# A change to a kernel

A Trainium2 kernel in Tile for eight cores. Each change is traced through the code before it is run; then its result is given, and at the end why.

## The inputs

From the reference program:

~~~python
D_MODEL = 1024
BATCH = 1
SEQ = 512
DEPTH = 2
HEAD_DIM = 64
N_EVEN = (DEPTH + 1) // 2
N_ODD = DEPTH // 2
NORM_EPS = 1e-6
D_FF = ((8 * D_MODEL // 3 + 255) // 256) * 256
POOL_WINDOWS = (2, 4, 8, 16)
POOL_GROUPS = len(POOL_WINDOWS)
POOL_WIDTH = D_MODEL // 4
POOL_GC = POOL_WIDTH // POOL_GROUPS
ATTN_Q_HEADS = (3 * D_MODEL // 4) // HEAD_DIM
ATTN_KV_HEADS = ATTN_Q_HEADS // 3
GQA_GROUP = ATTN_Q_HEADS // ATTN_KV_HEADS
WINDOW = 128
ATTN_BLOCK = 128
ROPE_THETA = 10000.0
EVEN_IN = POOL_WIDTH + (ATTN_Q_HEADS + 2 * ATTN_KV_HEADS) * HEAD_DIM
EVEN_MIX = POOL_WIDTH + ATTN_Q_HEADS * HEAD_DIM
CONV_CH = D_MODEL // 2
CONV_K = 31
SSM_INNER = D_MODEL
SSM_HEAD_DIM = 64
SSM_HEADS = SSM_INNER // SSM_HEAD_DIM
SSM_GROUPS = 4
SSM_STATE = 128
SSM_CONV = 4
SSM_CHUNK = 128
SSM_XBC = SSM_INNER + 2 * SSM_GROUPS * SSM_STATE
ODD_IN = 2 * CONV_CH + SSM_INNER + SSM_XBC + 2 * SSM_HEADS
ODD_MIX = CONV_CH + SSM_INNER
~~~

The reference program's inputs, by name, type and shape, before any split over the cores:

~~~text
x: bfloat16 [1, 512, 1024]
norm_w: bfloat16 [2, 6, 1024]
ffn_w_gate: bfloat16 [2, 2, 1024, 2816]
ffn_w_up: bfloat16 [2, 2, 1024, 2816]
ffn_w_down: bfloat16 [2, 2, 2816, 1024]
ev_w_in: bfloat16 [1, 1024, 1536]
ev_pool_w: bfloat16 [1, 4, 64, 64]
ev_pool_scale: bfloat16 [1, 256]
ev_sink: bfloat16 [1, 12]
ev_w_out: bfloat16 [1, 1024, 1024]
od_w_in: bfloat16 [1, 1024, 4128]
cv_dw_w: bfloat16 [1, 31, 512]
cv_dw_b: bfloat16 [1, 512]
cv_ln_g: bfloat16 [1, 512]
cv_ln_b: bfloat16 [1, 512]
ssm_conv_w: bfloat16 [1, 4, 2048]
ssm_conv_b: bfloat16 [1, 2048]
ssm_A_log: bfloat16 [1, 2, 16]
ssm_dt_bias: bfloat16 [1, 2, 16]
ssm_D: bfloat16 [1, 16]
ssm_norm_w: bfloat16 [1, 1024]
od_w_out: bfloat16 [1, 1536, 1024]
~~~

## The kernel

This version passes the check below. Parts that the changes do not touch are left out, as marked.

~~~python
import numpy as np
import concourse.bass as bass
from concourse import mybir
BF = mybir.dt.bfloat16
F32 = mybir.dt.float32
I32 = mybir.dt.int32
AF = mybir.ActivationFunctionType
OP = mybir.AluOpType
AX = mybir.AxisListType
GROUPS = [list(range(8))]
P = 128
D = 1024
# ... lines 13 to 15 left out
def input_shard_spec():
    every = ("core_a", "core_b", "hbm")
    pair = ("core_a", "core_b")
    return {
# ... lines 20 to 26 left out
        "cv_dw_b": (None, every),
        "ssm_A_log": (None, None, every),
        "ssm_dt_bias": (None, None, every),
        "ssm_D": (None, every),
    }
def _own_tokens(b, par):
    r = np.arange(8)[:, None]
    i = np.arange(16)[None, :]
    return (b * 256 + 32 * r + 16 * par + i).reshape(-1)
def _tables():
    t = {}
    inv = 1.0 / (10000.0 ** (np.arange(0, 64, 2, dtype=np.float32) / 64.0))
    ang = np.arange(512, dtype=np.float32)[:, None] * inv[None, :].astype(np.float32)
    cos = np.tile(np.cos(ang).T, (4, 1)).astype(np.float32)
    sin = np.tile(np.sin(ang).T, (4, 1)).astype(np.float32)
    t["kcs"] = np.stack([cos, sin], 1)
    q = np.zeros((2, P, 2, 2, P), np.float32)
    mask = np.zeros((2, P, 2, 384), np.float32)
    for par in range(2):
        for b in range(2):
            tok = _own_tokens(b, par)
            q[par, :, b, 0] = cos[:, tok] * 0.125
            q[par, :, b, 1] = sin[:, tok] * 0.125
            keys = 128 * b + np.arange(384)
            mask[par, :, b] = np.where(np.abs(tok[:, None] - keys[None]) <= 128, 0.0, NEG)
    t["qcs"] = q
    t["mask"] = mask
    rot = np.zeros((P, P), np.float32)
    for base in (0, 64):
        for i in range(32):
            rot[base + 32 + i, base + i] = -1.0
            rot[base + i, base + 32 + i] = 1.0
    t["rot"] = rot
    pm = np.zeros((4, 2, P, 2, 3, P), np.float32)
    for g, w in enumerate((2, 4, 8, 16)):
        full = np.zeros((512, 512), np.float32)
        for tt in range(512):
            lo, hi = max(tt - w // 2, 0), min(tt + w - w // 2, 512)
            full[lo:hi, tt] = 1.0 / (hi - lo)
            full[tt, tt] -= 1.0
        for par in range(2):
            for b in range(2):
                cols = full[128 * b:128 * b + 384][:, _own_tokens(b, par)]
                pm[g, par, :, b] = cols.reshape(3, P, P).transpose(1, 0, 2)
    t["pm"] = pm
    k = np.arange(P)
# ... lines 73 to 78 stand in the diff
    import contextlib
    with contextlib.ExitStack() as es:
        _body(tc, ins, outs, es)
def _body(tc, ins, outs, es):
    import contextlib
    nc = tc.nc
    V, A, G, T, SY = nc.vector, nc.scalar, nc.gpsimd, nc.tensor, nc.sync
    out = outs[0]
    import ml_dtypes
    tabs = _tables()
    def inline(name, arr, dt):
        a = arr.astype(ml_dtypes.bfloat16) if dt == BF else arr.astype(np.float32)
        return nc.inline_tensor(np.ascontiguousarray(a), name="tab_" + name)
    pid = nc.sync.partition_id()
    par = pid % 2
    grp = pid // 2
    ppar = nc.tensor.partition_id() % 2
    W = es.enter_context(tc.sbuf_pool(name="w", bufs=1))
    EV = contextlib.ExitStack()
    X = es.enter_context(tc.sbuf_pool(name="x", bufs=2))
    TMP = es.enter_context(tc.sbuf_pool(name="tmp", bufs=2))
    E_ = EV.enter_context(tc.sbuf_pool(name="even", bufs=1))
    cur = [W]
    PGU = es.enter_context(tc.psum_pool(name="pgu", bufs=3))
    PDN = es.enter_context(tc.psum_pool(name="pdn", bufs=3))
    PSM = es.enter_context(tc.psum_pool(name="psm", bufs=2))
    def wtile(shape, dt, name):
        return cur[0].tile(shape, dt, name=name, tag=name)
    def load(name, shape, dt, src, eng=SY):
        t = wtile(shape, dt, name)
        eng.dma_start(out=t[:], in_=src)
# ... lines 110 to 217 stand in the diff
            inc = cc.remote_dma_broadcast_einops(dst, src, remote_sem=recv, rearrange=pattern)
            cc.wait_inc(recv, inc, acquire=[dst])
    def allgather(dst, src, pattern, stream):
        with tc.collective(replica_groups=GROUPS, shared_outs=[dst], sems=1, stream=stream) as cc:
            (recv,) = cc.sems
            inc = cc.remote_dma_broadcast_einops(dst, src, remote_sem=recv, repeat=pattern)
            cc.wait_inc(recv, inc, acquire=[dst])
# ... lines 225 to 252 stand in the diff
        xw = TMP.tile([P, 8, 32], F32, name="xw", tag="xw")
        V.tensor_tensor(out=xw[:], in0=x[:], in1=bc_t(nwh[:, nidx, :], 32), op=OP.mult)
# ... lines 255 to 263 stand in the diff
        mw = TMP.tile([P, 8, 32], F32, name="mw", tag="mw")
        V.tensor_tensor(out=mw[:], in0=m, in1=bc_t(nwh[:, nidx, :], 32), op=OP.mult)
        r = rstd(sq)
        t = TMP.tile([P, 8, 32], F32, name="t", tag="t")
        V.tensor_tensor(out=t[:], in0=mw[:], in1=bc_j(r[:, 0:32]), op=OP.mult)
# ... lines 269 to 300 stand in the diff
        for r in range(8):
            mm(pm_[:].rearrange("p j t -> p (j t)"), ident[:], rcv[:, r, :], r == 0, r == 7)
        return pm_[:]
# ... lines 304 to 321 stand in the diff
    def rope(o, ps, n, cos, sin, width):
        raw = TMP.tile([P, 256], BF, name="raw", tag="raw")
        A.activation(raw[:n, :width], ps, AF.Copy)
        pr = PSM.tile([P, 256], F32, name="pr", tag="sm")
        mm(pr[:n, :width], rot[:n, :n], raw[:n, :width], True, True)
        t1 = TMP.tile([P, 256], F32, name="t1", tag="t1")
        V.tensor_tensor(out=t1[:n, :width], in0=ps, in1=cos, op=OP.mult)
        t2 = TMP.tile([P, 256], F32, name="t2", tag="t2")
        V.tensor_tensor(out=t2[:n, :width], in0=pr[:n, :width], in1=sin, op=OP.mult)
        V.tensor_tensor(out=o, in0=t1[:n, :width], in1=t2[:n, :width], op=OP.add)
    def even_in(b):
        xb = xn[b]
# ... lines 334 to 340 stand in the diff
        pt = PSM.tile([P, 2, 128], BF, name="vt", tag="sm")
        for i in range(2):
            T.transpose(pt[:, i, :], vu[:, i * 128:i * 128 + 128], ident[:])
        V.tensor_copy(out=VU[:, 2 * b:2 * b + 2, :], in_=pt[:])
        pq = PGU.tile([P, 2, P], F32, name="pq", tag="gu")
        for i, (lo, n) in enumerate(((0, 128), (128, 64))):
            for j in range(8):
                mm(pq[:n, i, :], wq[:, j, lo:lo + n], xb[:, :, j, bass.ds(ppar * 16, 16)], j == 0, j == 7)
        for i, n in enumerate((128, 64)):
            rope(Q[b][i][:], pq[:n, i, :], n, qcs[:n, b, 0, :], qcs[:n, b, 1, :], P)
    def even_attn(b):
        mix = X.tile([P, 2, P], BF, name="mix", tag="mix")
        pp = PSM.tile([P, P], F32, name="pp", tag="sm")
        for kb in range(3):
            mm(pp[:64, :], VU[:, b + kb, 64:128], pm[:, b, kb, :], kb == 0, kb == 2)
        pl = TMP.tile([64, P], BF, name="pl", tag="pl")
        V.tensor_copy(out=pl[:], in_=pp[:64, :])
        py = PSM.tile([P, P], F32, name="py", tag="sm")
        mm(py[:64, :], poolw[:], pl[:], True, True)
        V.tensor_scalar(out=mix[64:128, 1, :], in0=py[:64, :], scalar1=pscf[:], scalar2=None, op0=OP.mult)
        pts = [PDN.tile([P, 3, P], BF, name="pts", tag="dn") for _ in range(3)]
        for h in range(3):
            sc = PGU.tile([P, 384], F32, name="sc", tag="gu")
            lo = 64 * (h % 2)
            mm(sc[:], Q[b][h // 2][lo:lo + 64, :], KT[lo:lo + 64, b * 128:b * 128 + 384], True, False)
            mm(sc[:], ident[:], mask[:, b, :], False, True)
            mx = TMP.tile([P, 1], F32, name="mx", tag="mx")
            V.tensor_reduce(out=mx[:], in_=sc[:], axis=AX.X, op=OP.max)
            ng = TMP.tile([P, 1], F32, name="ng", tag="ng")
            V.tensor_scalar(out=ng[:], in0=mx[:], scalar1=sinkf[:, h:h + 1], scalar2=-1.0, op0=OP.max, op1=OP.mult)
            pr = TMP.tile([P, 384], BF, name="pr", tag="prb")
            dn = TMP.tile([P, 1], F32, name="dnm", tag="dnm")
            A.activation(pr[:], sc[:], AF.Exp, bias=ng[:], accum_out=dn[:])
            es_ = TMP.tile([P, 1], F32, name="es", tag="es")
            A.activation(es_[:], sinkf[:, h:h + 1], AF.Exp, bias=ng[:])
            V.tensor_tensor(out=dn[:], in0=dn[:], in1=es_[:], op=OP.add)
            rd = TMP.tile([P, 1], F32, name="rd", tag="rd")
            V.reciprocal(out=rd[:], in_=dn[:])
            pn = TMP.tile([P, 384], BF, name="pn", tag="pn")
            V.tensor_scalar(out=pn[:], in0=pr[:], scalar1=rd[:], scalar2=None, op0=OP.mult)
            for kb in range(3):
                T.transpose(pts[kb][:, h, :], pn[:, kb * 128:kb * 128 + 128], ident[:])
        po = PSM.tile([P, 3, P], F32, name="po", tag="sm")
        for kb in range(3):
            pt = TMP.tile([P, 3, P], BF, name="pt", tag="pt")
            if kb == 1:
                A.activation(pt[:], pts[kb][:], AF.Copy)
            else:
                V.tensor_copy(out=pt[:], in_=pts[kb][:])
            mm(po[:64], VU[:, b + kb, 0:64], pt[:], kb == 0, kb == 2)
        V.tensor_copy(out=mix[0:64, 0, :], in_=po[:64, 0, :])
# ... lines 392 to 398 stand in the diff
                for c in range(2):
                    mm(ps[:, jj, :], wov[:, c, 4 * jq + jj, :], mix[:, c, :], c == 0, c == 1)
            o = snd[:, :, 4 * jq:4 * jq + 4, :].rearrange("p s j t -> p j s t")
            i = ps[:].rearrange("p j (s t) -> p j s t", s=8)
            if jq:
                V.tensor_copy(out=o, in_=i)
            else:
                A.activation(o, i, AF.Copy)
        rcv = X.tile([P, 8, 8, 16], BF, name="esrcv", tag=f"esrcv{b}", bufs=1)
        alltoall(rcv[:].rearrange("p r j t -> p r (j t)"), snd[:].rearrange("p s j t -> p s (j t)"), "R p S f -> S p R f", f"s{b}")
        pm_ = PSM.tile([P, 8, 2, 16], F32, name="esum", tag="sm")
        for q in range(2):
            for g in range(4):
                mm(pm_[:, :, q, :], ident[:], rcv[:, 2 * g + q, :, :], g == 0, g == 3)
# ... lines 413 to 434 stand in the diff
    T.transpose(pt[:, 32:48], dwr[:], ident[:16, :16])
    T.transpose(pt[:, 48:80], vrow[:], ident[:32, :32])
# ... lines 437 to 459 stand in the diff
    V.memset(GT[:], 0.0)
    XP = wtile([P, 3, 516], BF, "XP")
    V.memset(XP[:], 0.0)
    ZS = wtile([P, 512], BF, "ZS")
    dtr = wtile([P, 4, 4], F32, "dtr")
    def odd_in(b):
        xb = xn[b]
        ps = PGU.tile([P, 2, 256], F32, name="oab", tag="gu")
        for i, w in enumerate((wab, wz)):
            for j in range(8):
                mm(ps[:, i, :], w[:, j, :], xb[:, :, j, :], j == 0, j == 7)
        th = TMP.tile([64, 256], BF, name="th", tag="th")
        A.activation(th[:], ps[64:128, 0, :], AF.Tanh, scale=0.5)
        c0 = 15 + 256 * b
        V.scalar_tensor_tensor(out=GT[0:64, c0:c0 + 256], in0=th[:], scalar=1.0, in1=ps[0:64, 0, :], op0=OP.add, op1=OP.mult)
        V.scalar_tensor_tensor(out=GT[64:128, c0 - 1:c0 + 255], in0=th[:], scalar=1.0, in1=ps[0:64, 0, :], op0=OP.add, op1=OP.mult)
        A.activation(ZS[:, b * 256:b * 256 + 256], ps[:, 1, :], AF.Silu)
        for s in range(3):
            p2 = PGU.tile([P, 256], F32, name="oxb", tag="gu")
            for j in range(8):
                mm(p2[:], wxbc[:, j, s, :], xb[:, :, j, :], j == 0, j == 7)
            V.tensor_copy(out=XP[:, s, 2 + b * 256:258 + b * 256], in_=p2[:])
        pd = PSM.tile([P, 2, 4], F32, name="pd", tag="sm")
        pdt = PSM.tile([4, 256], F32, name="pdt", tag="sm")
        for j in range(8):
            mm(pdt[:], wdt[:, j, :], xb[:, :, j, :], j == 0, j == 7)
        dtT = TMP.tile([4, 256], F32, name="dtT", tag="dtT")
        V.tensor_copy(out=dtT[:], in_=pdt[:])
        for i in range(2):
            mm(pd[:, i, :], dtT[:, i * 128:i * 128 + 128], identf[:], True, True)
        V.tensor_tensor(out=dtr[:, 2 * b:2 * b + 2, :], in0=pd[:], in1=dtbf[:].unsqueeze(1).to_broadcast([P, 2, 4]), op=OP.add)
    for b in range(2):
        odd_in(b)
    pc = PDN.tile([P, 512], F32, name="pc", tag="dn")
    for i in range(16):
        mm(pc[:64, :], DW[:, i, :], GT[:, 2 * i:2 * i + 512], i == 0, i == 15)
    cvs = wtile([64, 8, 2, 32], BF, "cvs")
    A.activation(cvs[:].rearrange("p s b t -> p b s t"), pc[:64, :].rearrange("p (b s t) -> p b s t", b=2, s=8), AF.Identity, bias=vec[0:64, 72:73])
    cvr = wtile([64, 8, 64], BF, "cvr")
    alltoall(cvr[:], cvs[:].rearrange("p s b t -> p s (b t)"), "R p S f -> S p R f", "s0")
    XBC = [wtile([P, 512], BF, f"xbc{s}") for s in range(3)]
    for s in range(3):
        ps = PGU.tile([P, 512], F32, name="c4", tag="gu")
        for k in range(4):
            mm(ps[:], CW[:, 4 * s + k, :], XP[:, s, k:k + 512], k == 0, k == 3)
        A.activation(XBC[s][:], ps[:], AF.Silu, bias=vec[:, 12 + s:13 + s])
# ... lines 506 to 511 stand in the diff
    A.activation(ex[:], ab[:], AF.Exp, scale=-1.0)
    ln = t16("ln")
    A.activation(ln[:], ex[:], AF.Ln, bias=1.0)
    dt = t16("dt")
    V.scalar_tensor_tensor(out=dt[:], in0=dtr[:], scalar=0.0, in1=ln[:], op0=OP.max, op1=OP.add)
    av = t16("av")
    V.tensor_tensor(out=av[:], in0=dt[:], in1=aneg[:].rearrange("p d h -> p (d h)").unsqueeze(1).to_broadcast([P, 4, 4]), op=OP.mult)
    ahi = t16("ahi", BF)
    V.tensor_copy(out=ahi[:], in_=av[:])
    alo = t16("alo", BF)
    V.tensor_tensor(out=alo[:], in0=av[:], in1=ahi[:], op=OP.subtract)
    nhi = t16("nhi", BF)
    V.tensor_scalar(out=nhi[:], in0=ahi[:], scalar1=-1.0, scalar2=None, op0=OP.mult)
    nlo = t16("nlo", BF)
    V.tensor_scalar(out=nlo[:], in0=alo[:], scalar1=-1.0, scalar2=None, op0=OP.mult)
    pa = PSM.tile([P, 2, 4, 4], F32, name="pa", tag="sm")
    mm(pa[:, 0].rearrange("p c k -> p (c k)"), onesf[:], av[:].rearrange("p c k -> p (c k)"), True, True)
    for d in range(2):
        mm(pa[:, 1, :, 2 * d:2 * d + 2], tri[:, d, :], av[:, :, 2 * d:2 * d + 2], True, True)
    tot = t16("tot")
    V.tensor_copy(out=tot[:], in_=pa[:, 0])
    dec = t16("dec")
    V.tensor_tensor(out=dec[:], in0=tot[:], in1=pa[:, 1], op=OP.subtract)
    A.activation(dec[:], dec[:], AF.Exp)
    V.tensor_tensor(out=dec[:], in0=dec[:], in1=dt[:], op=OP.mult)
    cdk = t16("cdk")
    A.activation(cdk[:], tot[:], AF.Exp)
    ptx = PDN.tile([P, 4, P], BF, name="ptx", tag="dn")
    ptb = PDN.tile([P, 4, P], BF, name="ptb", tag="dn")
    for c in range(4):
        T.transpose(ptx[:, c, :], xT[:, c * 128:c * 128 + 128], ident[:])
        T.transpose(ptb[:, c, :], BT[:, c * 128:c * 128 + 128], ident[:])
    Btok = wtile([P, 4, P], BF, "Btok")
    A.activation(Btok[:], ptb[:], AF.Copy)
# ... lines 546 to 548 left out
    for d in range(2):
        V.tensor_tensor(out=Xdt[:, d], in0=xv4, in1=dt[:, :, 2 * d:2 * d + 2].unsqueeze(3).to_broadcast([P, 4, 2, 64]), op=OP.mult)
        V.tensor_tensor(out=Xst[:, :, d], in0=xv4, in1=dec[:, :, 2 * d:2 * d + 2].unsqueeze(3).to_broadcast([P, 4, 2, 64]), op=OP.mult)
    pcb = PDN.tile([P, 4, P], F32, name="pcb", tag="dn")
    for c in range(4):
        mm(pcb[:, c, :], BT[:, c * 128:c * 128 + 128], CT[:, c * 128:c * 128 + 128], True, True)
    CBT = wtile([P, 4, P], BF, "CBT")
    A.activation(CBT[:], pcb[:], AF.Copy)
    pst = [PDN.tile([P, 2, 2, P], F32, name="pst", tag="dn") for _ in range(2)]
# ... lines 558 to 561 left out
    for d in range(2):
# ... lines 563 to 571 left out
        lo = 1 if d == 0 else 0
        V.tensor_copy(out=prevb[:, d, lo:lo + 3, :], in_=prev[:, d, lo:lo + 3, :])
    ML, CS = {}, {}
    for d in range(2):
        for h in range(2):
# ... lines 577 to 587 left out
            for c in range(4):
                mm(pl2[:, c, :], ahi[:, c, col:col + 1].to_broadcast([P, P]), trib[:, d, :], True, False)
                mm(pl2[:, c, :], alo[:, c, col:col + 1].to_broadcast([P, P]), trib[:, d, :], False, False)
                mm(pl2[:, c, :], trib[:, d, :], nhi[:, c, col:col + 1].to_broadcast([P, P]), False, False)
                mm(pl2[:, c, :], trib[:, d, :], nlo[:, c, col:col + 1].to_broadcast([P, P]), False, False)
                mm(pl2[:, c, :], ident[:], trineg[:, d, :], False, True)
            le = TMP.tile([P, 512], BF, name="le", tag="le")
            A.activation(le[:], pl2[:].rearrange("p c l -> p (c l)"), AF.Exp)
            ml = wtile([P, 4, P], BF, f"ml{d}{h}")
            V.tensor_tensor(out=ml[:].rearrange("p c l -> p (c l)"), in0=le[:], in1=CBT[:].rearrange("p c l -> p (c l)"), op=OP.mult)
            ML[d, h] = ml
    py = PSM.tile([P, 512], F32, name="py2", tag="sm")
    for c in range(4):
        cs_ = slice(c * 128, c * 128 + 128)
        mm(py[:, cs_], DS[:], xT[:, cs_], True, False)
        for h in range(2):
            o = py[64 * h:64 * h + 64, cs_]
            for d in range(2):
                if (d == 0 and c > 0) or (d == 1 and c < 3):
                    mm(o, prevb[:, d, c, 64 * h:64 * h + 64], CS[d, h][:, cs_], False, False)
                mm(o, Xdt[:, d, c, h, :], ML[d, h][:, c, :], False, d == 1)
    ysn = wtile([P, 8, 2, 32], BF, "ysn")
    V.tensor_tensor(out=ysn[:].rearrange("p s b t -> p b s t"), in0=py[:].rearrange("p (b s t) -> p b s t", b=2, s=8), in1=ZS[:].rearrange("p (b s t) -> p b s t", b=2, s=8), op=OP.mult)
    yrc = wtile([P, 8, 64], BF, "yrc")
    alltoall(yrc[:], ysn[:].rearrange("p s b t -> p s (b t)"), "R p S f -> S p R f", "s1")
    pmu = PSM.tile([P, 64], F32, name="pmu", tag="sm")
    for r in range(8):
        mm(pmu[:64, :], onesc[:], cvr[:, r, :], r == 0, r == 7)
    xc = wtile([64, 8, 64], F32, "xc")
    V.tensor_tensor(out=xc[:], in0=cvr[:], in1=bc_j(pmu[:64, :]), op=OP.subtract)
    sqc = wtile([64, 8, 64], BF, "sqc")
    A.activation(sqc[:], xc[:], AF.Square)
    rc = rstd(sqc, 8, onesc, 64, 64)
    V.tensor_tensor(out=xc[:], in0=xc[:], in1=bc_j(rc[:64, 0:64]), op=OP.mult)
    V.tensor_tensor(out=xc[:], in0=xc[:], in1=vec[0:64, 56:64].unsqueeze(2).to_broadcast([64, 8, 64]), op=OP.mult)
    V.tensor_tensor(out=xc[:], in0=xc[:], in1=vec[0:64, 64:72].unsqueeze(2).to_broadcast([64, 8, 64]), op=OP.add)
    GP = wtile([P, 4, 64], BF, "GP")
    xcv = xc[:].rearrange("p (r two) t -> p two r t", two=2)
    for two in range(2):
        A.activation(GP[64 * two:64 * two + 64], xcv[:, two], AF.Silu)
    sqy = wtile([P, 8, 64], BF, "sqy")
    A.activation(sqy[:], yrc[:], AF.Square)
    yw = wtile([P, 8, 64], F32, "yw")
    V.tensor_tensor(out=yw[:], in0=yrc[:], in1=bc_t(vec[:, 48:56], 64), op=OP.mult)
    ry = rstd(sqy, 8, None, P, 64)
# ... lines 633 to 648 stand in the diff
        xb = TMP.tile([P, 8, 32], BF, name="xb", tag="xb")
        V.tensor_copy(out=xb[:], in_=x[b][:])
        pt = PSM.tile([32, 8, P], BF, name="ot", tag="sm")
# ... lines 652 to 658 stand in the diff
            og = W.tile([P, 12, D], BF, name="og0", tag="odo")[0:32, 0:8, :]
        allgather(og, ot[:], "R p d -> S p R d", f"s{b}")
        SY.dma_start(out=out[0, b * 256:b * 256 + 256, :].rearrange("(r t) d -> t r d", t=32), in_=og)
~~~

## The check

Each version is built for the chip and then run in the instruction-level simulator with its race detector on. The run must end, and the outputs must be finite and agree with the reference within bounds. A version can fail by a data race, a semaphore race, a deadlock, NaN or inf, wrong values, a read of memory that it has not written, or a refusal by the build. The simulator fills memory that was never written with NaN and refuses most reads of bytes that still belong to an earlier tile. Tile gives a tile its slot at its first write; tiles of one tag take their slots in the order in which the code first writes them, while other ready work may be reordered; a deadlock over slots is found when the kernel is built.

## Change 1, to the kernel above

~~~diff
--- before.py
+++ after.py
@@ -73,6 +73,7 @@
     tri = np.stack([(k[:, None] <= k[None]), (k[:, None] >= k[None])], 1).astype(np.float32)
     t["tri"] = tri
     t["trineg"] = np.where(tri > 0, 0.0, NEG).astype(np.float32)
+    t["ident2"] = np.tile(np.eye(64, dtype=np.float32), (2, 1))
     t["ident"] = np.eye(P, dtype=np.float32)
     return t
 def kernel(tc, ins, outs):
@@ -110,108 +111,138 @@
         return t
     def mm(o, l, r, start, stop, **k):
         return T.matmul(o, lhsT=l, rhs=r, start=start, stop=stop, **k)
+    pending = []
+    def dma(o, i):
+        pending.append((o, i))
+    SYNC = mybir.DependencyInfo(mybir.DependencyClass.Sync, mybir.DependencyReason.DATA)
+    def release(n, after=None):
+        for _ in range(min(n, len(pending))):
+            o, i = pending.pop(0)
+            d = SY.dma_start(out=o, in_=i)
+            if after is not None:
+                tc.add_manual_dep(d.ins, after.ins.name, SYNC, reason="load pacing")
+    def load(name, shape, dt, src):
+        t = wtile(shape, dt, name)
+        dma(t[:], src)
+        return t
     xtok = []
     for b in range(2):
         t = wtile([32, D], BF, f"xtok{b}")
-        SY.dma_start(out=t[:], in_=ins["x"][0, bass.ds(pid * 32 + 256 * b, 32), :])
+        dma(t[:], ins["x"][0, bass.ds(pid * 32 + 256 * b, 32), :])
         xtok.append(t)
     ident = load("ident", [P, P], BF, inline("ident", tabs["ident"], BF)[:])
-    nw = load("nw", [P, 12, 8], BF, ins["norm_w"].rearrange("l n (p j) -> p (l n) j", p=P))
+    nwr = load("nwr", [96, P], BF, ins["norm_w"].rearrange("l n (j p) -> (l n j) p", p=P))
     ffw = {}
     def load_ffn(l, i):
         t = W.tile([P, 8704], BF, name=f"fw{l}{i}", tag=f"fw{i}")
-        wg = t[:, 0:2816].rearrange("p (j f) -> p j f", j=8)
-        wu = t[:, 2816:5632].rearrange("p (j f) -> p j f", j=8)
+        for k, n in enumerate(("ffn_w_gate", "ffn_w_up")):
+            w = ins[n][l, i].rearrange("(j p) f -> p j f", p=P)
+            for hh in range(2):
+                o = k * 2816 + hh * 1408
+                dma(t[:, o:o + 1408].rearrange("p (j f) -> p j f", j=4), w[:, 4 * hh:4 * hh + 4])
         wd = t[:, 5632:8704].rearrange("p (c d) -> p c d", c=3)
-        SY.dma_start(out=wg, in_=ins["ffn_w_gate"][l, i].rearrange("(p j) f -> p j f", p=P))
-        SY.dma_start(out=wu, in_=ins["ffn_w_up"][l, i].rearrange("(p j) f -> p j f", p=P))
-        SY.dma_start(out=wd[:, 0:2, :], in_=ins["ffn_w_down"][l, i, 0:256, :].rearrange("(c p) d -> p c d", p=P))
-        SY.dma_start(out=wd[0:96, 2, :], in_=ins["ffn_w_down"][l, i, 256:352, :])
-        ffw[(l, i)] = (wg, wu, wd)
+        dma(wd[:, 0, :], ins["ffn_w_down"][l, i, 0:128, :])
+        dma(wd[:, 1, :], ins["ffn_w_down"][l, i, 128:256, :])
+        dma(wd[0:96, 2, :], ins["ffn_w_down"][l, i, 256:352, :])
+        ffw[(l, i)] = t
     load_ffn(0, 0)
+    release(100)
     ones = wtile([P, P], BF, "ones")
     V.memset(ones[:], 1.0 / 1024.0)
     onesc = wtile([64, 64], BF, "onesc")
     V.memset(onesc[:], 1.0 / 512.0)
     onesf = wtile([P, P], F32, "onesf")
     V.memset(onesf[:], 1.0)
+    pnw = PSM.tile([P, 96], BF, name="pnw", tag="sm")
+    T.transpose(pnw[:], nwr[:], ident[:96, :96])
     nwh = wtile([P, 12, 8], F32, "nwh")
-    for l in range(2):
-        for n in range(6):
-            V.tensor_scalar(out=nwh[:, l * 6 + n, :], in0=nw[:, l * 6 + n, :], scalar1=0.5 if n in (1, 5) else 1.0, scalar2=None, op0=OP.mult)
+    V.tensor_copy(out=nwh[:].rearrange("p n j -> p (n j)"), in_=pnw[:])
+    for n in (1, 5, 7, 11):
+        V.tensor_scalar(out=nwh[:, n, :], in0=nwh[:, n, :], scalar1=0.5, scalar2=None, op0=OP.mult)
+    ww = wtile([P, 5, 8], F32, "ww")
+    nwp = nwh[:].rearrange("p (k two) j -> p k two j", two=2)
+    V.tensor_tensor(out=ww[:], in0=nwp[:, 0:5, 1, :], in1=nwp[:, 1:6, 0, :], op=OP.mult)
     cur[0] = E_
-    evw = ins["ev_w_in"][0].rearrange("(p j) c -> p j c", p=P)
-    wq = load("wq", [P, 8, 192], BF, evw[:, :, bass.ds(grp * 192 + 256, 192)])
+    evw = ins["ev_w_in"][0].rearrange("(j p) c -> p j c", p=P)
     wkk = wtile([P, 8, 128], BF, "wkk")
     wvu = wtile([P, 8, 128], BF, "wvu")
     for h in range(2):
-        SY.dma_start(out=wkk[:, :, h * 64:h * 64 + 64], in_=evw[:, :, bass.ds(grp * 64 + 1024, 64)])
-    SY.dma_start(out=wvu[:, :, 0:64], in_=evw[:, :, bass.ds(grp * 64 + 1280, 64)])
-    SY.dma_start(out=wvu[:, :, 64:128], in_=evw[:, :, bass.ds(grp * 64, 64)])
+        dma(wkk[:, :, h * 64:h * 64 + 64], evw[:, :, bass.ds(grp * 64 + 1024, 64)])
+    dma(wvu[:, :, 0:64], evw[:, :, bass.ds(grp * 64 + 1280, 64)])
+    dma(wvu[:, :, 64:128], evw[:, :, bass.ds(grp * 64, 64)])
+    wq = wtile([P, 8, 192], BF, "wq")
+    dma(wq[:, 0:4], evw[:, 0:4, bass.ds(grp * 192 + 256, 192)])
+    dma(wq[:, 4:8], evw[:, 4:8, bass.ds(grp * 192 + 256, 192)])
     rot = load("rot", [P, P], BF, inline("rot", tabs["rot"], BF)[:])
-    kcs = load("kcs", [P, 2, 512], F32, inline("kcs", tabs["kcs"], F32)[:])
+    kcs = load("kcs", [P, 2, 512], BF, inline("kcs", tabs["kcs"], BF)[:])
     qcs = wtile([P, 2, 2, P], F32, "qcs")
-    SY.dma_start(out=qcs[:], in_=inline("qcs", tabs["qcs"].reshape(2, P, -1), F32)[bass.ds(par, 1)].rearrange("o p (b c t) -> (o p) b c t", b=2, c=2))
+    dma(qcs[:], inline("qcs", tabs["qcs"].reshape(2, P, -1), F32)[bass.ds(par, 1)].rearrange("o p (b c t) -> (o p) b c t", b=2, c=2))
+    pm = wtile([P, 2, 3, P], BF, "pm")
+    dma(pm[:], inline("pm", tabs["pm"].reshape(8, P, -1), BF)[bass.ds(pid, 1)].rearrange("o p (b c t) -> (o p) b c t", b=2, c=3))
     mask = wtile([P, 2, 384], BF, "mask")
-    SY.dma_start(out=mask[:], in_=inline("mask", tabs["mask"].reshape(2, P, -1), BF)[bass.ds(par, 1)].rearrange("o p (b k) -> (o p) b k", b=2))
-    pm = wtile([P, 2, 3, P], BF, "pm")
-    SY.dma_start(out=pm[:], in_=inline("pm", tabs["pm"].reshape(8, P, -1), BF)[bass.ds(pid, 1)].rearrange("o p (b c t) -> (o p) b c t", b=2, c=3))
-    sinkb = load("sinkb", [P, 3], BF, ins["ev_sink"][0:1, :].partition_broadcast(P) if False else ins["ev_sink"][0:1, :].broadcast_to([P, 3]))
+    dma(mask[:], inline("mask", tabs["mask"].reshape(2, P, -1), BF)[bass.ds(par, 1)].rearrange("o p (b k) -> (o p) b k", b=2))
+    sinkb = load("sinkb", [P, 3], BF, ins["ev_sink"][0:1, :].broadcast_to([P, 3]))
     poolw = load("poolw", [64, 64], BF, ins["ev_pool_w"][0, 0])
     pscale = load("pscale", [64, 1], BF, ins["ev_pool_scale"].rearrange("o c -> c o"))
     wo = wtile([P, 2, D], BF, "wo")
-    SY.dma_start(out=wo[:, 0, :], in_=ins["ev_w_out"][0, bass.ds(grp * 192 + 256, 128), :])
-    SY.dma_start(out=wo[0:64, 1, :], in_=ins["ev_w_out"][0, bass.ds(grp * 192 + 384, 64), :])
-    SY.dma_start(out=wo[64:128, 1, :], in_=ins["ev_w_out"][0, bass.ds(grp * 64, 64), :])
-    pscf = wtile([64, 1], F32, "pscf")
-    V.tensor_copy(out=pscf[:], in_=pscale[:])
-    sinkf = wtile([P, 3], F32, "sinkf")
-    V.tensor_copy(out=sinkf[:], in_=sinkb[:])
+    dma(wo[:, 0, :], ins["ev_w_out"][0, bass.ds(grp * 192 + 256, 128), :])
+    dma(wo[0:64, 1, :], ins["ev_w_out"][0, bass.ds(grp * 192 + 384, 64), :])
+    dma(wo[64:128, 1, :], ins["ev_w_out"][0, bass.ds(grp * 64, 64), :])
+    n_even = len(pending)
     load_ffn(0, 1)
     cur[0] = W
-    odw = ins["od_w_in"][0].rearrange("(p j) c -> p j c", p=P)
-    wab = wtile([P, 8, 128], BF, "wab")
-    SY.dma_start(out=wab[:, :, 0:64], in_=odw[:, :, bass.ds(pid * 64, 64)])
-    SY.dma_start(out=wab[:, :, 64:128], in_=odw[:, :, bass.ds(pid * 64 + 512, 64)])
-    wz = load("wz", [P, 8, 128], BF, odw[:, :, bass.ds(pid * 128 + 1024, 128)])
-    wxbc = wtile([P, 8, 3, 128], BF, "wxbc")
-    SY.dma_start(out=wxbc[:, :, 0, :], in_=odw[:, :, bass.ds(pid * 128 + 2048, 128)])
-    SY.dma_start(out=wxbc[:, :, 1, :], in_=odw[:, :, bass.ds(grp * 128 + 3072, 128)])
-    SY.dma_start(out=wxbc[:, :, 2, :], in_=odw[:, :, bass.ds(grp * 128 + 3584, 128)])
-    wdt = wtile([P, 8, 4], BF, "wdt")
-    SY.dma_start(out=wdt[:, :, 0:2], in_=odw[:, :, bass.ds(pid * 2 + 4096, 2)])
-    SY.dma_start(out=wdt[:, :, 2:4], in_=odw[:, :, bass.ds(pid * 2 + 4112, 2)])
-    tri = load("tri", [P, 2, P], F32, inline("tri", tabs["tri"], F32)[:])
-    trib = load("trib", [P, 2, P], BF, inline("trib", tabs["tri"], BF)[:])
-    identf = load("identf", [4, 4], F32, inline("identf", tabs["ident"][:4, :4], F32)[:])
-    trineg = load("trineg", [P, 2, P], BF, inline("trineg", tabs["trineg"], BF)[:])
+    keep, pending[:] = list(pending), []
+    odw = ins["od_w_in"][0].rearrange("(j p) c -> p j c", p=P)
     rows = wtile([32, P], BF, "rows")
     V.memset(rows[:], 0.0)
     cw = ins["ssm_conv_w"][0]
     cb = ins["ssm_conv_b"]
     for s, off in enumerate((pid * 128, grp * 128 + 1024, grp * 128 + 1536)):
-        SY.dma_start(out=rows[4 * s:4 * s + 4, :], in_=cw[:, bass.ds(off, 128)])
-        SY.dma_start(out=rows[12 + s:13 + s, :], in_=cb[:, bass.ds(off, 128)])
+        dma(rows[4 * s:4 * s + 4, :], cw[:, bass.ds(off, 128)])
+        dma(rows[12 + s:13 + s, :], cb[:, bass.ds(off, 128)])
     dwr = wtile([16, P], BF, "dwr")
     V.memset(dwr[:], 0.0)
     dwsrc = ins["cv_dw_w"][0]
-    SY.dma_start(out=dwr[0:15, :], in_=dwsrc[0:30, :].rearrange("(i t) c -> i (t c)", t=2))
-    SY.dma_start(out=dwr[15:16, 0:64], in_=dwsrc[30:31, :])
+    dma(dwr[0:15, :], dwsrc[0:30, :].rearrange("(i t) c -> i (t c)", t=2))
+    dma(dwr[15:16, 0:64], dwsrc[30:31, :])
     vrow = wtile([32, P], BF, "vrow")
     V.memset(vrow[:], 0.0)
-    SY.dma_start(out=vrow[0:8, :], in_=ins["ssm_norm_w"].rearrange("o (r p) -> (o r) p", p=P))
-    SY.dma_start(out=vrow[8:16, 0:64], in_=ins["cv_ln_g"].rearrange("o (r p) -> (o r) p", p=64))
-    SY.dma_start(out=vrow[16:24, 0:64], in_=ins["cv_ln_b"].rearrange("o (r p) -> (o r) p", p=64))
-    SY.dma_start(out=vrow[24:25, 0:64], in_=ins["cv_dw_b"][:, :])
+    dma(vrow[0:8, :], ins["ssm_norm_w"].rearrange("o (r p) -> (o r) p", p=P))
+    dma(vrow[8:16, 0:64], ins["cv_ln_g"].rearrange("o (r p) -> (o r) p", p=64))
+    dma(vrow[16:24, 0:64], ins["cv_ln_b"].rearrange("o (r p) -> (o r) p", p=64))
+    dma(vrow[24:25, 0:64], ins["cv_dw_b"][:, :])
     alog = load("alog", [P, 2, 2], BF, ins["ssm_A_log"][0:1].broadcast_to([P, 2, 2]))
     dtb = load("dtb", [P, 2, 2], BF, ins["ssm_dt_bias"][0:1].broadcast_to([P, 2, 2]))
     dsk = wtile([P, 1], BF, "dsk")
     for h in range(2):
-        SY.dma_start(out=dsk[64 * h:64 * h + 64, :], in_=ins["ssm_D"][0:1, h:h + 1].broadcast_to([64, 1]))
+        dma(dsk[64 * h:64 * h + 64, :], ins["ssm_D"][0:1, h:h + 1].broadcast_to([64, 1]))
+    tri = load("tri", [P, 2, P], F32, inline("tri", tabs["tri"], F32)[:])
+    trib = load("trib", [P, 2, P], BF, inline("trib", tabs["tri"], BF)[:])
+    identf = load("identf", [4, 4], F32, inline("identf", tabs["ident"][:4, :4], F32)[:])
+    trineg = load("trineg", [P, 2, P], BF, inline("trineg", tabs["trineg"], BF)[:])
+    ident2 = load("ident2", [P, 64], BF, inline("ident2", tabs["ident2"], BF)[:])
+    n_small = len(pending)
+    wab = wtile([P, 8, 128], BF, "wab")
+    dma(wab[:, :, 0:64], odw[:, :, bass.ds(pid * 64, 64)])
+    dma(wab[:, :, 64:128], odw[:, :, bass.ds(pid * 64 + 512, 64)])
+    wz = wtile([P, 8, 128], BF, "wz")
+    wxbc = wtile([P, 8, 3, 128], BF, "wxbc")
+    for hh in range(2):
+        js = slice(4 * hh, 4 * hh + 4)
+        dma(wz[:, js], odw[:, js, bass.ds(pid * 128 + 1024, 128)])
+        dma(wxbc[:, js, 0, :], odw[:, js, bass.ds(pid * 128 + 2048, 128)])
+        dma(wxbc[:, js, 1, :], odw[:, js, bass.ds(grp * 128 + 3072, 128)])
+        dma(wxbc[:, js, 2, :], odw[:, js, bass.ds(grp * 128 + 3584, 128)])
+    wdt = wtile([P, 8, 4], BF, "wdt")
+    dma(wdt[:, :, 0:2], odw[:, :, bass.ds(pid * 2 + 4096, 2)])
+    dma(wdt[:, :, 2:4], odw[:, :, bass.ds(pid * 2 + 4112, 2)])
+    odd_pending, pending[:] = list(pending), keep
     odo = wtile([P, 12, D], BF, "odo")
     odo_y, odo_g = odo[:, 0:8], odo[:, 8:12]
-    SY.dma_start(out=odo_y, in_=ins["od_w_out"][0, 512:1536, :].rearrange("(r p) d -> p r d", p=P))
-    SY.dma_start(out=odo_g, in_=ins["od_w_out"][0, 0:512, :].rearrange("(r p) d -> p r d", p=P))
+    def load_odo():
+        for r in range(12):
+            lo = 512 + r * 128 if r < 8 else (r - 8) * 128
+            dma(odo[:, r, :], ins["od_w_out"][0, lo:lo + 128, :])
     def alltoall(dst, src, pattern, stream):
         with tc.collective(replica_groups=GROUPS, shared_outs=[dst], sems=1, stream=stream) as cc:
             (recv,) = cc.sems
@@ -225,28 +256,30 @@
     def rstd(sq, n=8, ones_t=None, np_=P, width=32):
         ps = PSM.tile([P, 64], F32, name="st", tag="sm")
         o = ones if ones_t is None else ones_t
+        w_ = (slice(0, np_), slice(0, width))
         for j in range(n):
-            mm(ps[:np_, :width], o[:np_, :np_], sq[:np_, j, :], j == 0, j == n - 1)
+            mm(ps[w_], o[:np_, :np_], sq[:np_, j, :], j == 0, j == n - 1)
         r = TMP.tile([P, 64], F32, name="r", tag="r")
-        w_ = (slice(0, np_), slice(0, width))
         ms = TMP.tile([P, 64], F32, name="ms", tag="ms")
         V.tensor_scalar(out=ms[w_], in0=ps[w_], scalar1=EPS, scalar2=None, op0=OP.add)
-        sh = TMP.tile([P, 64], I32, name="sh", tag="sh")
-        V.tensor_scalar(out=sh[w_], in0=ms[w_].bitcast(I32), scalar1=1, scalar2=None, op0=OP.arith_shift_right)
         y = TMP.tile([P, 64], F32, name="y", tag="y")
-        V.tensor_scalar(out=y[w_].bitcast(I32), in0=sh[w_], scalar1=-1.0, scalar2=float(0x5F3759DF), op0=OP.mult, op1=OP.add)
+        V.tensor_scalar(out=y[w_].bitcast(I32), in0=ms[w_].bitcast(I32), scalar1=-0.5, scalar2=float(0x5F3759DF), op0=OP.mult, op1=OP.add)
         for it in range(2):
             a = TMP.tile([P, 64], F32, name="na", tag="na")
             V.scalar_tensor_tensor(out=a[w_], in0=y[w_], scalar=-0.5, in1=y[w_], op0=OP.mult, op1=OP.mult)
             V.tensor_tensor(out=a[w_], in0=a[w_], in1=ms[w_], op=OP.mult)
-            o = r if it else TMP.tile([P, 64], F32, name="y1", tag="y1")
-            V.scalar_tensor_tensor(out=o[w_], in0=a[w_], scalar=1.5, in1=y[w_], op0=OP.add, op1=OP.mult)
-            y = o
+            o_ = r if it else TMP.tile([P, 64], F32, name="y1", tag="y1")
+            V.scalar_tensor_tensor(out=o_[w_], in0=a[w_], scalar=1.5, in1=y[w_], op0=OP.add, op1=OP.mult)
+            y = o_
         return r
     def bc_t(w, t):
         return w.unsqueeze(2).to_broadcast([P, 8, t])
     def bc_j(r, n=8):
         return r.unsqueeze(1).to_broadcast([r.shape[0], n, r.shape[1]])
+    def gather(snd, b):
+        xn = X.tile([P, 8, 8, 32], BF, name="xn", tag=f"xn{b}", bufs=1)
+        allgather(xn[:], snd, "R p j t -> S p R j t", f"s{b}")
+        return xn
     def prenorm_send(x, nidx, b):
         sq = TMP.tile([P, 8, 32], BF, name="sq", tag="sq")
         A.activation(sq[:], x[:], AF.Square)
@@ -255,9 +288,16 @@
         r = rstd(sq)
         snd = TMP.tile([P, 8, 32], BF, name="agsnd", tag=f"agsnd{b}", bufs=2)
         V.tensor_tensor(out=snd[:], in0=xw[:], in1=bc_j(r[:, 0:32]), op=OP.mult)
-        xn = X.tile([P, 8, 8, 32], BF, name="xn", tag=f"xn{b}", bufs=1)
-        allgather(xn[:], snd[:], "R p j t -> S p R j t", f"s{b}")
-        return xn
+        return gather(snd[:], b)
+    def send_scale(x, b):
+        sq = TMP.tile([P, 8, 32], BF, name="sq", tag="sq")
+        A.activation(sq[:], x[:], AF.Square)
+        r = rstd(sq)
+        rs = TMP.tile([P, 32], F32, name="rs", tag=f"rs{b}")
+        V.tensor_copy(out=rs[:], in_=r[:, 0:32])
+        ra = X.tile([P, 8, 32], F32, name="ra", tag=f"ra{b}")
+        allgather(ra[:], rs[:], "R p t -> S p R t", f"r{b}")
+        return ra
     def postnorm(m, x, nidx, b):
         sq = TMP.tile([P, 8, 32], BF, name="sq", tag="sq")
         A.activation(sq[:], m, AF.Square)
@@ -269,32 +309,62 @@
         xo = X.tile([P, 8, 32], F32, name="xs", tag=f"xs{b}")
         V.tensor_tensor(out=xo[:], in0=t[:], in1=x[:], op=OP.add)
         return xo
-    def ffn(b, key, xn):
-        wg, wu, wd = ffw[key]
+    def into_ffn(m, x, nidx, b):
+        sq = TMP.tile([P, 8, 32], BF, name="sq", tag="sq")
+        A.activation(sq[:], m, AF.Square)
+        mww = TMP.tile([P, 8, 32], F32, name="mww", tag="mww")
+        V.tensor_tensor(out=mww[:], in0=m, in1=bc_t(ww[:, nidx // 2, :], 32), op=OP.mult)
+        xw = TMP.tile([P, 8, 32], F32, name="xw", tag="xw")
+        V.tensor_tensor(out=xw[:], in0=x[:], in1=bc_t(nwh[:, nidx + 1, :], 32), op=OP.mult)
+        mw = TMP.tile([P, 8, 32], F32, name="mw", tag="mw")
+        V.tensor_tensor(out=mw[:], in0=m, in1=bc_t(nwh[:, nidx, :], 32), op=OP.mult)
+        r = rstd(sq)
+        t = TMP.tile([P, 8, 32], F32, name="t", tag="t")
+        V.tensor_tensor(out=t[:], in0=mww[:], in1=bc_j(r[:, 0:32]), op=OP.mult)
+        snd = TMP.tile([P, 8, 32], BF, name="agsnd", tag=f"agsnd{b}", bufs=2)
+        V.tensor_tensor(out=snd[:], in0=t[:], in1=xw[:], op=OP.add)
+        xn = gather(snd[:], b)
+        t2 = TMP.tile([P, 8, 32], F32, name="t2", tag="t2x")
+        V.tensor_tensor(out=t2[:], in0=mw[:], in1=bc_j(r[:, 0:32]), op=OP.mult)
+        xo = X.tile([P, 8, 32], F32, name="xs", tag=f"xs{b}")
+        V.tensor_tensor(out=xo[:], in0=t2[:], in1=x[:], op=OP.add)
+        return xo, (xn, send_scale(xo, b))
+    def ffn(b, key, xr, loads=(0, 0, 0, 0, 0, 0, 0)):
+        xn, ra = xr
+        fw = ffw[key]
+        assert not any(o.tensor is fw.tensor for o, _ in pending), key
+        rb = ra[:].rearrange("p r t -> p (r t)")
         h = X.tile([P, 3, 256], BF, name="h", tag="h")
         for f in range(3):
             M = MS[f]
             ps = PGU.tile([P, 2, 256], F32, name="gu", tag="gu")
-            for g, w in enumerate((wg, wu)):
+            for g in range(2):
                 for j in range(8):
-                    mm(ps[:M, g, :], w[:, j, f * 128:f * 128 + M], xn[:, :, j, :], j == 0, j == 7)
+                    o = g * 2816 + j * 352 + f * 128
+                    k = mm(ps[:, g, :], fw[:, o:o + 128], xn[:, :, j, :], j == 0, j == 7)
+            gr = TMP.tile([P, 256], F32, name="gr", tag="gr")
+            V.tensor_tensor(out=gr[:M], in0=ps[:M, 0, :], in1=rb[:M], op=OP.mult)
             sg = TMP.tile([P, 256], BF, name="sg", tag="sg")
-            A.activation(sg[:M], ps[:M, 0, :], AF.Silu)
-            V.tensor_tensor(out=h[:M, f, :], in0=sg[:M], in1=ps[:M, 1, :], op=OP.mult)
+            A.activation(sg[:M], gr[:M], AF.Silu)
+            ur = TMP.tile([P, 256], BF, name="ur", tag="ur")
+            V.tensor_tensor(out=ur[:M], in0=ps[:M, 1, :], in1=rb[:M], op=OP.mult)
+            V.tensor_tensor(out=h[:M, f, :], in0=sg[:M], in1=ur[:M], op=OP.mult)
+            release(loads[f], k)
         snd = X.tile([P, 8, 8, 32], BF, name="rssnd", tag=f"rssnd{b}", bufs=1)
-        wdv = wd.rearrange("p c (q j) -> p c j q", j=8)
+        wdv = fw[:, 5632:8704].rearrange("p (c j q) -> p c j q", c=3, j=8)
         for jp in range(4):
             ps = PDN.tile([P, 2, 256], F32, name="dn", tag="dn")
             for jj in range(2):
                 for f in range(3):
                     M = MS[f]
-                    mm(ps[:, jj, :], wdv[:M, f, 2 * jp + jj, :], h[:M, f, :], f == 0, f == 2)
+                    k = mm(ps[:, jj, :], wdv[:M, f, 2 * jp + jj, :], h[:M, f, :], f == 0, f == 2)
             o = snd[:, :, 2 * jp:2 * jp + 2, :].rearrange("p s j t -> p j s t")
             i = ps[:].rearrange("p j (s t) -> p j s t", s=8)
-            if jp % 2:
+            if jp == 3:
                 V.tensor_copy(out=o, in_=i)
             else:
                 A.activation(o, i, AF.Copy)
+            release(loads[3 + jp], k)
         rcv = X.tile([P, 8, 256], BF, name="rsrcv", tag=f"rsrcv{b}", bufs=1)
         alltoall(rcv[:], snd[:].rearrange("p s j t -> p s (j t)"), "R p S f -> S p R f", f"s{b}")
         pm_ = PSM.tile([P, 8, 32], F32, name="sum", tag="sm")
@@ -304,18 +374,26 @@
     x = []
     for b in range(2):
         pt = PSM.tile([P, 8, 32], BF, name="xt", tag="sm")
-        xv = xtok[b][:].rearrange("t (p j) -> t j p", j=8)
+        xv = xtok[b][:].rearrange("t (j p) -> t j p", j=8)
         for j in range(8):
             T.transpose(pt[:, j, :], xv[:, j, :], ident[:32, :32])
         xs = X.tile([P, 8, 32], F32, name="xs", tag=f"xs{b}")
         V.tensor_copy(out=xs[:], in_=pt[:])
         x.append(xs)
-    xn = [prenorm_send(x[b], 0, b) for b in range(2)]
-    for b in range(2):
-        m = ffn(b, (0, 0), xn[b])
+    xn = [None, None]
+    for b in range(2):
+        snd = TMP.tile([P, 8, 32], BF, name="agsnd", tag=f"agsnd{b}", bufs=2)
+        V.tensor_tensor(out=snd[:], in0=x[b][:], in1=bc_t(nwh[:, 0, :], 32), op=OP.mult)
+        xn[b] = (gather(snd[:], b), send_scale(x[b], b))
+    for b in range(2):
+        m = ffn(b, (0, 0), xn[b], (2, 2, 2, 1, 1, 1, 0) if b == 0 else (2, 2, 2, 1, 1, 1, 0))
         x[b] = postnorm(m, x[b], 1, b)
         xn[b] = prenorm_send(x[b], 2, b)
     cur[0] = E_
+    pscf = wtile([64, 1], F32, "pscf")
+    V.tensor_copy(out=pscf[:], in_=pscale[:])
+    sinkf = wtile([P, 3], F32, "sinkf")
+    V.tensor_copy(out=sinkf[:], in_=sinkb[:])
     KT = wtile([P, 512], BF, "KT")
     VU = wtile([P, 4, 128], BF, "VU")
     Q = [[wtile([P, P], BF, f"q{b}0"), wtile([64, P], BF, f"q{b}1")] for b in range(2)]
@@ -334,7 +412,8 @@
         ps = PGU.tile([P, 2, 256], F32, name="kv", tag="gu")
         for i, w in enumerate((wkk, wvu)):
             for j in range(8):
-                mm(ps[:, i, :], w[:, j, :], xb[:, :, j, :], j == 0, j == 7)
+                k = mm(ps[:, i, :], w[:, j, :], xb[:, :, j, :], j == 0, j == 7)
+            release(2, k)
         rope(KT[:, b * 256:b * 256 + 256], ps[:, 0, :], P, kcs[:, 0, b * 256:b * 256 + 256], kcs[:, 1, b * 256:b * 256 + 256], 256)
         vu = TMP.tile([P, 256], BF, name="vu", tag="vu")
         A.activation(vu[:], ps[:, 1, :], AF.Copy)
@@ -392,7 +471,7 @@
         A.activation(mix[64:128, 0, :], po[:64, 1, :], AF.Copy)
         V.tensor_copy(out=mix[0:64, 1, :], in_=po[:64, 2, :])
         snd = X.tile([P, 8, 8, 16], BF, name="essnd", tag=f"essnd{b}", bufs=1)
-        wov = wo[:].rearrange("p c (q j) -> p c j q", j=8)
+        wov = wo[:].rearrange("p c (j q) -> p c j q", j=8)
         for jq in range(2):
             ps = PDN.tile([P, 4, P], F32, name="eo", tag="dn")
             for jj in range(4):
@@ -413,22 +492,15 @@
         return pm_[:].rearrange("p j q t -> p j (q t)")
     for b in range(2):
         even_in(b)
+    load_ffn(1, 0)
+    pending.extend(odd_pending)
+    load_odo()
     for b in range(2):
         m = even_attn(b)
-        x[b] = postnorm(m, x[b], 3, b)
-        xn[b] = prenorm_send(x[b], 4, b)
-    for b in range(2):
-        if b == 0:
-            load_ffn(1, 0)
-        m = ffn(b, (0, 1), xn[b])
-        x[b] = postnorm(m, x[b], 5, b)
-        xn[b] = prenorm_send(x[b], 6, b)
-    for b in range(2):
-        if b == 0:
-            load_ffn(1, 1)
-        m = ffn(b, (1, 0), xn[b])
-        x[b] = postnorm(m, x[b], 7, b)
-        xn[b] = prenorm_send(x[b], 8, b)
+        x[b], xn[b] = into_ffn(m, x[b], 3, b)
+    for b in range(2):
+        m = ffn(b, (0, 1), xn[b], (4, 4, 4, 3, 3, 3, 0))
+        x[b], xn[b] = into_ffn(m, x[b], 5, b)
     cur[0] = W
     pt = PSM.tile([P, 128], BF, name="vt1", tag="sm")
     T.transpose(pt[:, 0:32], rows[:], ident[:32, :32])
@@ -437,23 +509,23 @@
     vec = wtile([P, 80], F32, "vec")
     V.tensor_copy(out=vec[:], in_=pt[:, 0:80])
     CW = wtile([P, 12, P], BF, "CW")
-    for i in range(12):
-        G.tensor_scalar(out=CW[:, i, :], in0=ident[:], scalar1=vec[:, i:i + 1], scalar2=None, op0=OP.mult)
+    V.tensor_tensor(out=CW[:], in0=ident[:].unsqueeze(1).to_broadcast([P, 12, P]), in1=vec[:, 0:12].unsqueeze(2).to_broadcast([P, 12, P]), op=OP.mult)
     DW = wtile([P, 16, 64], BF, "DW")
     dwh = wtile([P, 16], F32, "dwh")
     V.tensor_scalar(out=dwh[:], in0=vec[:, 32:48], scalar1=0.5, scalar2=None, op0=OP.mult)
-    for i in range(16):
-        G.tensor_scalar(out=DW[0:64, i, :], in0=ident[0:64, 0:64], scalar1=dwh[0:64, i:i + 1], scalar2=None, op0=OP.mult)
-        G.tensor_scalar(out=DW[64:128, i, :], in0=ident[64:128, 64:128], scalar1=dwh[64:128, i:i + 1], scalar2=None, op0=OP.mult)
+    V.tensor_tensor(out=DW[:], in0=ident2[:].unsqueeze(1).to_broadcast([P, 16, 64]), in1=dwh[:].unsqueeze(2).to_broadcast([P, 16, 64]), op=OP.mult)
     dskf = wtile([P, 1], F32, "dskf")
     V.tensor_copy(out=dskf[:], in_=dsk[:])
     DS = wtile([P, P], BF, "DS")
-    G.tensor_scalar(out=DS[:], in0=ident[:], scalar1=dskf[:], scalar2=None, op0=OP.mult)
-    aneg = wtile([P, 2, 2], F32, "aneg")
-    A.activation(aneg[:], alog[:], AF.Exp)
-    V.tensor_scalar(out=aneg[:], in0=aneg[:], scalar1=-1.0, scalar2=None, op0=OP.mult)
+    V.tensor_scalar(out=DS[:], in0=ident[:], scalar1=dskf[:], scalar2=None, op0=OP.mult)
     dtbf = wtile([P, 4], F32, "dtbf")
     V.tensor_copy(out=dtbf[:], in_=dtb[:].rearrange("p a b -> p (a b)"))
+    load_ffn(1, 1)
+    for b in range(2):
+        m = ffn(b, (1, 0), xn[b], (2, 2, 2, 1, 1, 1, 1))
+        x[b] = postnorm(m, x[b], 7, b)
+        xn[b] = prenorm_send(x[b], 8, b)
+    release(100)
     EV.close()
     cur[0] = es.enter_context(tc.sbuf_pool(name="odd", bufs=1, reuse_waits="tile"))
     GT = wtile([P, 544], BF, "GT")
@@ -506,6 +578,10 @@
     xT, BT, CT = XBC
     def t16(name, dt=F32):
         return wtile([P, 4, 4], dt, name)
+    A.preload_act_table_set("natural_log_exp_and_others")
+    aneg = wtile([P, 2, 2], F32, "aneg")
+    A.activation(aneg[:], alog[:], AF.Exp)
+    V.tensor_scalar(out=aneg[:], in0=aneg[:], scalar1=-1.0, scalar2=None, op0=OP.mult)
     ab = t16("ab")
     V.scalar_tensor_tensor(out=ab[:], in0=dtr[:], scalar=-1.0, in1=dtr[:], op0=OP.mult, op1=OP.max)
     ex = t16("ex")
@@ -633,16 +709,15 @@
     YN = wtile([P, 8, 64], BF, "YN")
     V.tensor_tensor(out=YN[:], in0=yw[:], in1=bc_j(ry[:, 0:64]), op=OP.mult)
     po = PDN.tile([P, 8, 64], F32, name="po2", tag="dn")
-    ogv = odo_g.rearrange("p r (q j) -> p r j q", j=8)
-    oyv = odo_y.rearrange("p r (q j) -> p r j q", j=8)
+    ogv = odo_g.rearrange("p r (j q) -> p r j q", j=8)
+    oyv = odo_y.rearrange("p r (j q) -> p r j q", j=8)
     for j in range(8):
         for r in range(4):
             mm(po[:, j, :], ogv[:, r, j, :], GP[:, r, :], r == 0, False)
         for r in range(8):
             mm(po[:, j, :], oyv[:, r, j, :], YN[:, r, :], False, r == 7)
     for b in range(2):
-        x[b] = postnorm(po[:, :, 32 * b:32 * b + 32], x[b], 9, b)
-        xn[b] = prenorm_send(x[b], 10, b)
+        x[b], xn[b] = into_ffn(po[:, :, 32 * b:32 * b + 32], x[b], 9, b)
     for b in range(2):
         m = ffn(b, (1, 1), xn[b])
         x[b] = postnorm(m, x[b], 11, b)
@@ -652,7 +727,7 @@
         for j in range(8):
             T.transpose(pt[:, j, :], xb[:, j, :], ident[:])
         ot = W.tile([32, D], BF, name="ot", tag=f"xtok{b}")
-        V.tensor_copy(out=ot[:].rearrange("t (p j) -> t j p", j=8), in_=pt[:])
+        V.tensor_copy(out=ot[:].rearrange("t (j p) -> t j p", j=8), in_=pt[:])
         if b:
             og = W.tile([P, 8704], BF, name="og1", tag="fw0")[0:32, 0:8192].rearrange("p (r d) -> p r d", r=8)
         else:
~~~

### Trace

1. Hunks in order.
- Tables: adds `ident2` [128,64].
- Loads: all go through the list `pending` and `release(n, after)`; model axis changes from `(p j)` to `(j p)`; `nwr` plus a PE transpose replaces `nw`; new `ww`; `ffw` keeps the FFN weights' tile itself instead of the views `(wg, wu, wd)`; `kcs` becomes BF; `odo` loads deferred.
- `rstd`: shift folded into `scalar1=-0.5`.
- New `gather`, `send_scale` (streams `r0`,`r1`; tags `rs{b}`,`ra{b}`) and `into_ffn` (tags `mww`,`t2x`).
- `ffn`: takes `(xn, ra)`; gate and up are scaled after the matmul (`gr`,`ur`); `release` is called on matmuls.
- Even and odd: output views follow `(j q)`; `CW`, `DW`, `DS` move to V; `aneg` moves after `A.preload_act_table_set`; layer calls reordered.

2. Is every load emitted before its first read? The first list is xtok 2, ident 1, nwr 1, ffn(0,0) 4+3 = 11; `release(100)` empties it before `T.transpose(pnw[:], nwr[:], ...)`.
The even list is wkk 2, wvu 2, wq 2, rot, kcs, qcs, pm, mask, sinkb, poolw, pscale (8) and wo 3 = 17, then ffn(0,1) 7 = 24.
ffn(0,0) releases 2+2+2+1+1+1+0 = 9 per half, 18 in all: all 17 even loads plus one of ffn(0,1). `pscf` and `sinkf` now stand after that loop, so `pscale` and `sinkb` are written. `even_in` makes four calls of `release(2, k)`, and the remaining 6 go out. So ffn(0,1) finds its seven loads issued.

3. Second half of the list: ffn(1,0) 7, then `odd_pending`, then 12 for odo. `odd_pending` is 6 (rows) + 2 (dwr) + 4 (vrow) + 2 (alog, dtb) + 2 (dsk) + 5 tables = 21 small, plus wab 2, the hh loop 8 and wdt 2 = 33. Total 52.
ffn(0,1) releases 4·3+3·3 = 21 per half, 42 in all. The 7 + 21 needed by `T.transpose(pt[:, 0:32], rows[:], ...)`, `dtb`, `dsk`, `ident2` and the assert for (1,0) are inside 42. Ten remain, and `load_ffn(1, 1)` makes 17. ffn(1,0) releases 10 per half, then `release(100)` follows. odd_in and ffn(1,1) find everything written. The swaps `keep, pending[:] = list(pending), []` copy before clearing, so nothing is lost.

4. Can the deferred loads form a slot cycle? Tags `fw0` and `fw1` have one slot. fw10 is first written during ffn(0,1), after the last read of fw00 in ffn(0,0). fw11 is first written no sooner than ffn(1,0), after ffn(0,1), the last user of fw01. odd weights and odo take W tags with no earlier tile. The edge `tc.add_manual_dep(d.ins, after.ins.name, SYNC, ...)` makes a DMA follow an already emitted matmul, and no such matmul reads that DMA's tile. No cycle.

5. Does the widened stationary `fw[:, o:o + 128]` read unwritten bytes? For f=2, o = g·2816 + j·352 + 256. g=0, j=0 covers 256..383, with 32 columns of the next j. g=0, j=7 covers 2720..2847, reaching into the up block. g=1, j=7 covers 5536..5663, with 32 columns of `wd[:, 0, :]`, written on all 128 partitions. The unwritten rows 96..127 lie at 7680 and up. Outputs 96..127 are skipped by `ps[:M, ...]`. Closed. The two groups in one bank run one after the other, so the second start flag clears bits but not the first's finished data, as the Trainium skill's PSUM page states.

6. Layout. x comes in by `"t (j p) -> t j p"`; weights are `(j p)`; nwr row is (l n j), so `nwh` is (n j); wd, wo, odo views are `(j q)`; `ot` is written `(j p)`. A gate half has o = k·2816 + hh·1408 with j·352 + f inside, which is what `o = g * 2816 + j * 352 + f * 128` reads. odo row r<8 comes from 512+128r, else (r−8)·128, as before. All views agree.

7. Norm arithmetic. ww[k] = nwh[2k+1]·nwh[2k+2]; nidx 3, 5, 9 take k = 1, 2, 4: right pairs, formed after the 0.5 factors on 1, 5, 7, 11. `snd = mww*r + x*nwh[n+1]` is the new x times the next weight, without its scale. `send_scale(xo, b)` gathers that scale; the ones matmul puts it on every partition. `rb` columns are (r t), the order of `xn[:, :, j, :]`. Silu gets the scaled gate, and up is scaled once. Tuples reach ffn at all four layers; `even_in` and `odd_in` get plain tiles from `prenorm_send`.

8. `rstd`: i·(−0.5)+0x5F3759DF in fp32 instead of −(i>>1)+0x5F3759DF. The Trainium skill says VectorE computes in fp32 and integers are exact only below 2^24; the loss is tens of units in a seed that two Newton steps refine. The rename to `o_` keeps `o` as the ones tile. BF `kcs` costs under half a percent in K, comparable with other bf16 roundings.

9. Constants. DW: row p of `ident2` has its one at p mod 64, matching both old halves. CW is ident[p,q]·vec[p,i]. These are two SBUF inputs both starting at partition 0. `gr` and `ur` read one PSUM input each. `pnw` takes a PSM slot and is freed by the copy.

10. Slots. PSM has two. In `into_ffn` m is read by Square, `mww` and `mw`, all before and independent of the statistic; m plus one `st` fit. `r` lives past the gather to `t2`; `send_scale` takes the second slot of `r`, and the next taker waits for a read already emitted. `xs{b}`, `ra{b}` and `rs{b}` have two each.

11. Collectives. `ra` is written by every core under its own `cc.sems` with `acquire=[dst]`, on `r{b}`; `rs` has two slots and is not rewritten in place. Calls come in the same code order on all cores. How streams order among themselves is not printed, but each wait names its own semaphore.

12. Space, per partition. Growth in X and TMP: `mww`, `t2x`, `gr` 2048 each, `ur` 1024, `rs` 512, `ra` 4096, less `sh` 512: 11264 bytes. Visible W: xtok 4096, fw 34816, odo 24576, odd weights 10304, CW/DW/DS 5376, the rest about 5400: about 84600. X: xs 4096, xn 8192, ra 4096, h 3072, rssnd 8192, rsrcv 8192, mix 1024, essnd 4096, esrcv 4096 = 45056. TMP about 38200. Odd pool, taking `prev` as [P,2,4,128] F32, about 41400. Sum about 209300 of about 208 KiB. Lines 558 to 561 and 577 to 587 are left out and may hold another temporary, so the total cannot be fully formed. Visible lines fit, with little to spare.

13. Ranking. No certain fault was found. The riskiest new read is the 128-wide weight slice ending at 5664, closed by `dma(wd[:, 0, :], ...)` covering all partitions. The deferred loads close by the counts 18, 24, 42 and `release(100)`. What remains is SBUF space and `A.preload_act_table_set`, whose behaviour is not printed. The forecast is a pass, with a refused build as the main alternative.

Verdict before the run: it passes the check (chance of passing: 66 in 100).

### Result

The version passed the check.

## Why change 1 passed

A near version read memory that it had not written, or went out of bounds:

~~~text
concourse.bass_interp.WorkerFailure: Worker process crashed during simulation: 1 (exit code 1), 2 (exit code 1), 4 (exit code 1), 5 (exit code 1), 6 (exit code 1), 7 (exit code 1), 8 (exit code 1)
Worker 1 raised RuntimeError: Attempt to read data for sbuf tensor fw10_827 (id: 161) accessed memory that's potentially conflicting with
- fw00_123 (line 137, id: 10)
(The other workers' errors are in this exception's `raised`, and on stderr.)
~~~

From that version to this one:

~~~diff
--- before.py
+++ after.py
@@ -192,4 +192,5 @@
     load_ffn(0, 1)
     cur[0] = W
+    keep, pending[:] = list(pending), []
     odw = ins["od_w_in"][0].rearrange("(j p) c -> p j c", p=P)
     rows = wtile([32, P], BF, "rows")
@@ -236,4 +237,5 @@
     dma(wdt[:, :, 0:2], odw[:, :, bass.ds(pid * 2 + 4096, 2)])
     dma(wdt[:, :, 2:4], odw[:, :, bass.ds(pid * 2 + 4112, 2)])
+    odd_pending, pending[:] = list(pending), keep
     odo = wtile([P, 12, D], BF, "odo")
     odo_y, odo_g = odo[:, 0:8], odo[:, 8:12]
@@ -331,4 +333,5 @@
         xn, ra = xr
         fw = ffw[key]
+        assert not any(o.tensor is fw.tensor for o, _ in pending), key
         rb = ra[:].rearrange("p r t -> p (r t)")
         h = X.tile([P, 3, 256], BF, name="h", tag="h")
@@ -491,4 +494,5 @@
         even_in(b)
     load_ffn(1, 0)
+    pending.extend(odd_pending)
     load_odo()
     for b in range(2):
@@ -496,5 +500,5 @@
         x[b], xn[b] = into_ffn(m, x[b], 3, b)
     for b in range(2):
-        m = ffn(b, (0, 1), xn[b], (3, 3, 3, 1, 1, 1, 1))
+        m = ffn(b, (0, 1), xn[b], (4, 4, 4, 3, 3, 3, 0))
         x[b], xn[b] = into_ffn(m, x[b], 5, b)
     cur[0] = W
@@ -519,5 +523,5 @@
     load_ffn(1, 1)
     for b in range(2):
-        m = ffn(b, (1, 0), xn[b], (2, 2, 2, 2, 1, 1, 1))
+        m = ffn(b, (1, 0), xn[b], (2, 2, 2, 1, 1, 1, 1))
         x[b] = postnorm(m, x[b], 7, b)
         xn[b] = prenorm_send(x[b], 8, b)
~~~

The place most likely to break is the load queue. `release` pops `pending` from the front, so a tile is written ahead of its first reader only if enough entries leave before that reader is emitted.

In this version `load_ffn(1, 0)` is queued before `pending.extend(odd_pending)`, so fw10's 7 loads stand first, then 33 odd loads, then 12 for `odo`. `ffn(b, (0, 1), ...)` with `(4, 4, 4, 3, 3, 3, 0)` releases 21 per half, 42 in all. That covers the 7 and the 21 small loads, the last of which, `ident2`, is read before `ffn(b, (1, 0), ...)`.

In the near version the odd loads stood in front. Of 17 + 7 + 33 = 57 entries, `ffn(0, 0)` released 18 and `even_in` 8, leaving 31. `(3, 3, 3, 1, 1, 1, 1)` released 26 more. Five odd loads were still ahead of fw10's seven when `ffn(1, 0)` emitted its first matmul, so `fw10` had no write and the shared `fw0` slot still belonged to `fw00`: the pair in the message. The deciding rule, that a slot is given at the first write and an earlier tile's bytes are refused, is the check's; the counts are the code's.

The new assert would stop such a build; not run.

On a chip. No chip run of this version is shown, and a pass in the simulator leaves that open.

The trace in hindsight. The forecast was right. Steps 2 and 3 decided it: 24 queued with 18 released and 6 more in `even_in`; then 52 queued, 42 released and 28 needed. The recount gives the same numbers. Step 12 rested partly on left-out lines, and step 11 on stream ordering that is not printed; both say so. The pass settles the doubt about SBUF space, since the version was built, and, for the simulator only, the doubts about the preload call and the streams. Step 13 put the wide weight slice above the queue order, but it also named the counts that closed the queue.

To carry over. When loads are deferred into a first-in first-out list, recount at each reader how many entries were queued ahead of its tile and how many were released before that reader is emitted.
